# A change to a kernel

A Trainium2 kernel in raw Bass. Each change is traced through the code before it is run; then its result is given, and at the end why.

## The inputs

From the reference program:

~~~python
D_MODEL = 1024
BATCH = 1
SEQ = 1024
DEPTH = 1
DEC_BATCH = 8
DEC_SEQ = 4
PAST_LEN = 4096
PAGE_SIZE = 128
POOL_WINDOWS = (2, 4, 8, 16)
N_POOL_GROUPS = len(POOL_WINDOWS)
POOL_WIDTH = D_MODEL // 2
POOL_GROUP = POOL_WIDTH // N_POOL_GROUPS
POOL_HIST = max(POOL_WINDOWS) - 1
ATTN_GROUPS = ((128, 1), (512, 4), (2048, 16))
N_ATTN_GROUPS = len(ATTN_GROUPS)
HEAD_DIM = 64
HEADS_PER_GROUP = D_MODEL // 256
GROUP_WIDTH = HEADS_PER_GROUP * HEAD_DIM
ROPE_THETA = 10000.0
QB = 128
D_FF = 11 * D_MODEL // 4
CONV_W = 3
RMS_EPS = 1e-6
GATE_OFF = POOL_WIDTH + 3 * N_ATTN_GROUPS * GROUP_WIDTH
IN_WIDTH = GATE_OFF + 2 * D_MODEL
kernel_name = 'hybrid_pool_dilated_attn_convffn_step'
_drawn_inputs = setup_inputs
def setup_inputs(seed: int = 0) -> dict:
    key = jax.random.key(seed)
    ks = iter(jax.random.split(key, 32))
    def nrm(shape, scale):
        return scale * jax.random.normal(next(ks), shape, jnp.float32)
    wb = [min(w, PAST_LEN) for w, _ in ATTN_GROUPS]
    kvs = (DEPTH, DEC_BATCH)
    hd = (HEADS_PER_GROUP, HEAD_DIM)
    return {
        'x_prompt': nrm((BATCH, SEQ, D_MODEL), 1.0),
        'x_sample': nrm((DEC_BATCH, DEC_SEQ, D_MODEL), 1.0),
        'state_pool': nrm((DEPTH, DEC_BATCH, POOL_HIST, POOL_WIDTH), 1.0),
        'cache_k_w128': nrm(kvs + (wb[0],) + hd, 1.0),
        'cache_v_w128': nrm(kvs + (wb[0],) + hd, 1.0),
        'cache_k_w512': nrm(kvs + (wb[1],) + hd, 1.0),
        'cache_v_w512': nrm(kvs + (wb[1],) + hd, 1.0),
        'cache_k_w2048': nrm(kvs + (wb[2],) + hd, 1.0),
        'cache_v_w2048': nrm(kvs + (wb[2],) + hd, 1.0),
        'state_ffn_conv': nrm((DEPTH, DEC_BATCH, CONV_W - 1, 2 * D_FF), 1.0),
        'norm_mix_pre': 1.0 + nrm((DEPTH, D_MODEL), 0.05),
        'norm_mix_post': 1.0 + nrm((DEPTH, D_MODEL), 0.05),
        'norm_ffn_pre': 1.0 + nrm((DEPTH, D_MODEL), 0.05),
        'norm_ffn_post': 1.0 + nrm((DEPTH, D_MODEL), 0.05),
        'w_in': nrm((DEPTH, D_MODEL, IN_WIDTH), D_MODEL ** -0.5),
        'b_gate': nrm((DEPTH, 2 * D_MODEL), 0.1),
        'pool_w': nrm((DEPTH, N_POOL_GROUPS, POOL_GROUP, POOL_GROUP), POOL_GROUP ** -0.5),
        'pool_scale': 1.0 + nrm((DEPTH, POOL_WIDTH), 0.1),
        'w_branch_pool': nrm((DEPTH, POOL_WIDTH, D_MODEL), POOL_WIDTH ** -0.5),
        'w_branch_attn': nrm((DEPTH, GROUP_WIDTH, D_MODEL), GROUP_WIDTH ** -0.5),
        'w_out': nrm((DEPTH, D_MODEL, D_MODEL), D_MODEL ** -0.5),
        'ffn_w_up': nrm((DEPTH, D_MODEL, 2 * D_FF), D_MODEL ** -0.5),
        'ffn_conv_w': nrm((DEPTH, CONV_W, 2 * D_FF), CONV_W ** -0.5),
        'ffn_conv_b': nrm((DEPTH, 2 * D_FF), 0.02),
        'ffn_w_down': nrm((DEPTH, D_FF, D_MODEL), D_FF ** -0.5),
    }
def setup_inputs(seed=0):
    import zlib
    import numpy as np
    out = dict(_drawn_inputs(seed))
    spreads = {}
    factors = {'ffn_conv_b': 3.542}
    for name, (base, spread) in spreads.items():
        noise = np.random.default_rng([zlib.crc32(name.encode()), seed]).standard_normal(out[name].shape)
        drawn = base * np.exp(spread * noise) if base else spread * noise
        out[name] = __import__('jax').numpy.asarray(drawn.astype(out[name].dtype))
    for name, factor in factors.items():
        out[name] = (out[name] * factor).astype(out[name].dtype)
    return out
~~~

## The kernel

This version passes the check below. Parts that the changes do not touch are left out, as marked.

~~~python
from contextlib import ExitStack
import numpy as np
import concourse.bass as bass
from concourse import mybir
F32 = mybir.dt.float32
F32R = mybir.dt.float32r
ALU = mybir.AluOpType
ACT = mybir.ActivationFunctionType
AX_X = mybir.AxisListType.X
P = 128
D = 1024
KC = D // P
TP = 1024
NB, NT = 8, 4
TS = NB * NT
T = TP + TS
PAST = 4096
NH, DH = 4, 64
GW = NH * DH
WINDOWS = ((128, 1), (512, 4), (2048, 16))
NG = len(WINDOWS)
QKV = 3 * GW
POOLS = (2, 4, 8, 16)
PW = 512
HIST = 15
GATE = PW + NG * QKV
# ... lines 27 to 30 left out
NTILE = 9
LAST = T - P
OWN = P - TS
NBLK = 3
BW = T // NBLK
HALF, BH, HK = T // 2, T // 4, KC // 2
ORDER = (0, 4, 1, 5, 2, 6, 3, 7, 8)
# ... lines 38 to 41 left out
NU = 8
STRIDE = (1, 4, 8)
def first_token(g, u):
    return (u * P, TP // 2 * (u % 2) + u // 2, u)[g]
def has_prev(g, u):
    return (u > 0, u % 2 == 1, False)[g]
def constants():
    inv = (np.float32(10000.0) ** (-np.arange(0, DH, 2, dtype=np.float32) / np.float32(DH))).astype(np.float32)
    pos = np.concatenate([np.arange(TP), np.tile(PAST + np.arange(NT), NB)]).astype(np.float32)
    ang = (pos[:, None] * inv[None, :]).astype(np.float32)
# ... lines 52 to 58 stand in the diff
    mask[:, 0] = np.where(k >= q, 0, MASKED)
    mask[:, 1] = np.where(k <= q, 0, MASKED)
    mask[:, 2] = np.where((k <= q) & (k % 2 == q % 2), 0, MASKED)
    t = (np.arange(P) // NH % NT)[:, None]
    smask = np.zeros((P, P + NT), np.float32)
    smask[:, :P] = np.where(k >= t, 0, MASKED)
    smask[:, P:] = np.where(np.arange(NT)[None, :] <= t, 0, MASKED)
    cnt = np.ones((P, 4, 16), np.float32)
    for g, w in enumerate(POOLS):
        cnt[:, g] = w / np.minimum(np.arange(16) + 1, w)
    return {"c_ident": np.eye(P, dtype=np.float32), "c_rope": rope, "c_mask": mask, "c_smask": smask, "c_count": cnt}
def build(nc, io):
    ctx = ExitStack()
    with ctx:
# ... lines 73 to 75 left out
        def at(offset):
            place = [base + offset]
            def sb(name, shape, dt=F32):
                t = nc.alloc_sbuf_tensor_at(name, shape, dt, offset=place[0])
                place[0] += -(-4 * int(np.prod(shape[1:])) // 64) * 64
                assert place[0] <= nc.sbuf_usable_end, name
                return t
            sb.end = lambda: place[0] - base
            return sb
        sb = at(0)
# ... lines 86 to 98 left out
        PNAT = sb.end()
        pnat = sb("pnat", [HIST + TS, PW])
        sat = sb("sat", [TS, GW])
        SAT_END = sb.end()
# ... lines 103 to 114 left out
        hT_hi = sb("hT_hi", [P, KC, T], F32R)
        hT_lo = sb("hT_lo", [P, KC, T], F32R)
        V = sb.end()
        sb = at(TW)
        wv_hi = sb("wv_hi", [P, KC, GW], F32R)
        wv_lo = sb("wv_lo", [P, KC, GW], F32R)
        qw_stage = [sb(f"qw_stage{s}", [P, 2 * GW]) for s in range(4)]
        assert sb.end() <= HT
        sb = at(V)
        xnat = sb("xnat", [P, NTILE, D])
        X_END = sb.end()
        sb = at(V)
        wqk_hi = sb("wqk_hi", [P, KC, 2 * GW], F32R)
        wqk_lo = sb("wqk_lo", [P, KC, 2 * GW], F32R)
        W_END = sb.end()
        rt1 = sb("rt1", [P, 2 * GW])
        rt2 = sb("rt2", [P, 2 * GW])
        assert sb.end() <= X_END
        sb = at(X_END)
        zr = [sb(f"zr{s}", [P, 2 * GW]) for s in range(3)]
# ... lines 135 to 137 left out
        rope = sb("rope", [P, NG * NU + 1, 96])
        vsm = sb("vsm", [P, GW])
        QKV_END = sb.end()
        sb = at(W_END)
# ... lines 142 to 147 left out
        sb = at(Y)
# ... lines 149 to 151 left out
        merged = sb("merged", [P, KC, T])
        SPT = sb.end()
        sPT = sb("sPT", [P, NG, P])
        SPT_END = sb.end()
# ... lines 156 to 161 stand in the diff
        assert sb.end() <= SAT_END and sb_.end() <= SPT_END
        sb = at(Z)
        vr = [sb(f"vr{s}", [P, GW]) for s in range(10)]
        QKT = sb.end()
# ... lines 166 to 173 left out
        sb = at(PM)
# ... lines 175 to 177 left out
        sb = at(Z)
# ... lines 179 to 181 left out
        sb = at(Y)
# ... lines 183 to 188 left out
        sb = at(V)
# ... lines 190 to 201 left out
        sb = at(V)
# ... lines 203 to 213 left out
        sb = at(V)
# ... lines 215 to 220 left out
        sb = at(HT)
# ... lines 222 to 227 left out
        row = at(PNAT)("row", [P, D])
        sb = at(Z + 4 * KC * T)
# ... lines 230 to 236 left out
        sb = at(HT)
# ... lines 238 to 261 left out
        sb = at(XB + 3 * 4 * D)
# ... lines 263 to 266 left out
        sb = at(Z + 4 * KC * T)
# ... lines 268 to 272 left out
        for i, sb in ((2, at(Y)), (3, at(Z))):
# ... lines 274 to 280 left out
        sb, sb_ = at(Y + 4 * HK * T), at(Z + 4 * HK * T)
# ... lines 282 to 286 left out
        NWD, LATE = 4, 2
        DOWN = [(G, f) for G in range(3) for f in range(FC)]
        PS = ctx.enter_context(nc.psum_tensor("PS", [P, 8, 512], F32))
        zs = nc.dram_tensor("zs", (NG, TS, QKV), F32, kind="Internal").ap()
        zv = nc.dram_tensor("zv", (NG - 1, TP, GW), F32, kind="Internal").ap()
        os_ = nc.dram_tensor("os", (NG, TP, OW), F32, kind="Internal").ap()
        ats = nc.dram_tensor("ats", (TS * NH, DH), F32, kind="Internal").ap()
# ... lines 294 to 307 left out
        def rows_of(dram, g, u):
            if g == 0:
                return dram[u * P:u * P + P, :]
            if g == 1:
# ... lines 312 to 319 stand in the diff
            return x[:, k, t0:t0 + step * (P - 1) + 1:step]
        def stored(g, u):
            return u == NU - 1 if g == 0 else g == 2 or u % 2 == 1
        def keep_rows(dram, g, u):
# ... lines 324 to 335 left out
        def tile_of(n):
            return (TP, TS) if n == 8 else (n * P, P)
        def need(engine, s, count):
            if count > 0:
                engine.wait_ge(s, count)
# ... lines 341 to 354 left out
        ht_hi = [sem(f"ht_hi{n}") for n in range(2)]
        ht_done = [sem(f"ht_done{n}") for n in range(2)]
# ... lines 357 to 360 left out
        v_done = sem("v_done")
        v_ready = sem("v_ready")
        rope_part = sem("rope_part")
        rope_done = sem("rope_done")
# ... lines 365 to 368 left out
        zsm_out = sem("zsm_out")
# ... lines 370 to 418 left out
        s_step = sem("s_step")
# ... lines 420 to 459 left out
        w_sum, w_hi, w_lo, p_done, u_out, c_out = a_max, a_qkT, a_negm, a_turned, a_exp, a_out
# ... lines 461 to 470 left out
        def _(sp):
# ... lines 472 to 483 left out
            def load_qw(g, part, k):
                q, width = g * 16 + 8 * part + k, (GW, 2 * GW)[part]
                c0 = PW + g * QKV + (2 * GW, 0)[part]
# ... lines 487 to 570 left out
            sp.wait_ge(rope_done, NG * NTILE)
# ... lines 572 to 596 left out
            def load_ga(i):
                for a in range(2):
                    c0 = GATE + D + (2 * i + a) * P
# ... lines 600 to 626 left out
            def load_up(f):
                sp.wait_ge(w_lo, f * 7 + (U0 - 5))
# ... lines 629 to 633 left out
                sp.wait_ge(w_lo, f * 7 + (U0 - 2))
# ... lines 635 to 641 left out
            for i, n in enumerate(ORDER):
                t0, rows = tile_of(n)
                sp.wait_ge(o_x2, i + 1 + 2)
                sp.dma_start(x2s[t0:t0 + rows, :], xb[i % 4][0:rows, :]).then_inc(x2_out, 16)
# ... lines 646 to 663 left out
            def load_down(q):
                G, f = DOWN[q]
                slot, c0 = q % NWD, 3 * P * G
# ... lines 667 to 672 left out
                sp.dma_start(as_stage[slot][:, 0:wide], acts[f * P:f * P + P, c0:c0 + wide]).then_inc(wd_in[slot], 16)
            sp.wait_ge(w_lo, 7 * FC - 5 + U0)
# ... lines 675 to 678 left out
            sp.wait_ge(w_lo, 7 * FC - 2 + U0)
# ... lines 680 to 689 left out
            for q in range(NWD, len(DOWN)):
                load_down(q)
                if q == 8:
# ... lines 693 to 697 left out
                    sp.dma_start(xnat[0:TS, 8, :], x2s[TP:T, :]).then_inc(x_in[2], 16)
# ... lines 699 to 714 left out
        def _(pool):
            pool.memset(eps[:, :], EPS).then_inc(pool_set, 1)
            pool.wait_ge(gain_in, 16)
            for dst, src in ((mask[:, :], io["c_mask"].rearrange("p b k -> p (b k)")), (smask[:, :], io["c_smask"]), (count[:, :, :], io["c_count"]),
                             (par_a[0:16, :], io["b_gate"][0].rearrange("(j p) -> j p", p=P)),
                             (par_a[16:20, :], io["pool_scale"][0].rearrange("(j p) -> j p", p=P)),
                             (par_a[20:20 + 2 * FC, :], io["ffn_conv_b"][0].rearrange("(j p) -> j p", p=P)),
                             (par_a[20 + 2 * FC:NPAR_A, :], io["ffn_conv_w"][0, 2].rearrange("(j p) -> j p", p=P)),
# ... lines 723 to 731 stand in the diff
                    pool.dma_start(zv[g - 1, u * P:u * P + P, :], vnat[u % 4][:, :]).then_inc(vn_out[u % 4], 16)
                    if g == 2 or u >= 4:
                        r0 = u * P if g == 2 else (u - 4) * P
                        pool.dma_start(outs["v", g, "p"][0, r0:r0 + P, :], vnat[u % 4][:, :]).then_inc(vn_out[u % 4], 16)
# ... lines 736 to 742 stand in the diff
                n = g * NU + u
                pool.wait_ge(a_out, n + 1)
                pool.dma_start(rows_of(os_[g], g, u), ost[n % 4][:, :]).then_inc(ost_out[n % 4], 16)
            def sample_product(g, b):
                n = g * NB + b
                pool.wait_ge(sk_in[n % 2], 32 * (n // 2 + 1))
                k = kt[n % 2][:, 0:1, :].to_broadcast([P, NT, GW]) if g == 0 else kt[n % 2][:, :, :]
                pool.tensor_tensor(qb[n % 2][:, :, :], k, qb[n % 2][:, :, :], ALU.mult).then_inc(s_prod, 1)
# ... lines 751 to 769 left out
            pool.wait_ge(zsm_out, 32 * NG)
# ... lines 771 to 781 left out
            for i, n in enumerate(ORDER):
# ... lines 783 to 788 left out
                pool.tensor_tensor(t_sum[4][:, :, a:b], h1[:, HK:KC, a:b], t_sum[2][:, :, a:b], ALU.subtract).then_inc(t_sums, 1)
            for x, (n, b) in enumerate(((4, 0), (4, 1), (1, 0), (1, 1))):
                pool.wait_ge(t_hi_done, U0 + 5 + x)
                pool.tensor_tensor(t_lo[n][:, :, b * BH:(b + 1) * BH], t_sum[n][:, :, b * BH:(b + 1) * BH],
                                   t_hi[n][:, :, b * BH:(b + 1) * BH].bitcast(F32), ALU.subtract).then_inc(t_sums, 1)
            pool.wait_ge(o_mm, 9 + 2)
            pool.memset(chist[:, :, :], 0.0).then_inc(pool_set, 1)
            def sums(f):
                x11, x12, x21, x22 = (tw_stage[a][:, h * HK:(h + 1) * HK, :] for a in range(2) for h in range(2))
                pool.wait_ge(w_lo, f * 7 + (U0 - 1))
                pool.wait_ge(wq_in[1][0], f * 16 + (WQ0[1] + 16))
                pool.wait_ge(wq_in[1][1], f * 16 + (WQ0[1] + 16))
                pool.tensor_tensor(ws_sum[0][:, :, :], x21, x22, ALU.add).then_inc(w_sum, 1)
                pool.wait_ge(wq_in[0][0], f * 16 + (WQ0[0] + 16))
                pool.wait_ge(w_sum, f * 4 + (U0 + 1))
                pool.tensor_tensor(ws_sum[1][:, :, :], ws_sum[0][:, :, :], x11, ALU.subtract).then_inc(w_sum, 1)
                pool.tensor_tensor(ws_sum[2][:, :, :], x11, x21, ALU.subtract).then_inc(w_sum, 1)
                pool.wait_ge(w_lo, f * 7 + U0)
                pool.wait_ge(wq_in[0][1], f * 16 + (WQ0[0] + 16))
                pool.wait_ge(w_sum, f * 4 + (U0 + 2))
                pool.tensor_tensor(ws_sum[3][:, :, :], x12, ws_sum[1][:, :, :], ALU.subtract).then_inc(w_sum, 1)
# ... lines 810 to 828 left out
        def _(pe):
# ... lines 830 to 835 left out
            def turn_tile(u, tiles, n, s, bank):
                pe.wait_ge(hn_ready[u], n + 1)
                pe.wait_ge(ht_done[u], n + 1)
                for c in range(KC):
# ... lines 840 to 849 stand in the diff
                    pe.wait_ge(ht_done[0], n + 1 + 2)
# ... lines 851 to 856 stand in the diff
                last.then_inc(v_done, 1)
            def qk_slot(g, j):
                bank = (j + 1) % 2
# ... lines 860 to 871 stand in the diff
                n = g * NU + u
                pe.wait_ge(rope_done, g * NTILE + u + 2)
                need(pe, a_qkT, n)
                bank = 6 if g == 2 else 2
                if (g, u) == (2, 0):
                    pe.wait_ge(a_pT_hi, 2 * NU)
                for c in range(4):
                    last = pe.transpose(PS[:, bank, c * P:(c + 1) * P], zr[(u + 1) % 3][:, c * P:(c + 1) * P], ident[:, :])
# ... lines 880 to 882 left out
            def score_unit(g, u):
                n = g * NU + u
                pe.wait_ge(a_qkT, n + 1)
                need(pe, a_max, n)
# ... lines 887 to 949 left out
            def channels(pair, s, kc, x_hi, x_lo, free, copied, between=None, first=None):
                bank = 3 * s if first is None else first
# ... lines 952 to 961 left out
            def map_pooled(m):
                bank = (3, 0, 3, 3)[m]
# ... lines 964 to 973 left out
            pe.wait_ge(rope_done, NG * NTILE)
# ... lines 975 to 1068 left out
            def out_tile(i):
                t0, rows = tile_of(ORDER[i])
# ... lines 1071 to 1085 left out
            def turn_out(i):
                rows, bank = tile_of(ORDER[i])[1], 6 if i == 8 else 4 + 2 * (i % 2)
                pe.wait_ge(hn_ready[1], i + 1)
                pe.wait_ge(ht_done[1], i + 2 if i == 8 else i + 1)
# ... lines 1090 to 1109 left out
            def product(n, q, slot, bank, blocks=(0, 1)):
                hi, lo = RIGHT[n]
                pe.wait_ge(w_lo, q + (U0 + 1))
# ... lines 1113 to 1156 left out
            pe.wait_ge(ht_done[1], 7 + 2)
# ... lines 1158 to 1163 left out
            for G in range(3):
                tiles = [(3 * G + x, (3 * G + x) % 4, x * P) for x in range(3)]
                def part(f, n, pair, t0):
                    slot, rows = (G * FC + f) % NWD, tile_of(n)[1]
                    if n == 8:
                        passes = ((2 * TS, wd_hi), (TS, wd_lo))
# ... lines 1170 to 1193 left out
                for x, (n, pair, t0) in enumerate(late):
                    for f in range(FC - LATE, FC):
                        pe.wait_ge(wd_lo_done, G * FC + f + 1)
                        mm = part(f, n, pair, t0)
# ... lines 1198 to 1202 left out
        def _(act):
# ... lines 1204 to 1207 left out
            def split_turned(u, n):
                t0, c0 = (TP, OWN) if n == 8 else (n * P, 0)
                bank = 2 + 2 * u + 2 * (n % 2)
                act.wait_ge(ht_turned[u], n + 1 + 2)
# ... lines 1212 to 1217 stand in the diff
            act.activation(rms[:, 0, 0:1], eps[:, 0:1], ACT.Sqrt)
            def square(n):
                act.wait_ge(xr_in[n % 4], 16 * (n // 4 + 1 + (n == 8)))
                act.wait_ge(ss_done, n + 1)
# ... lines 1222 to 1225 left out
            def split_qw(g, part, k):
                width, dst = ((GW, wv_hi), (2 * GW, wqk_hi))[part]
                act.wait_ge(qw_in[k % 4], g * 64 + 16 * (2 * part + k // 4 + 1))
                if k == 0:
# ... lines 1230 to 1240 stand in the diff
            def copy_turned(g, u):
                act.wait_ge(a_turned, g * NU + u + 1)
                act.activation(qkT[u % 3][:, :, :].rearrange("p c t -> p (c t)"), PS[:, 6 if g == 2 else 2, :],
                               ACT.Copy).then_inc(a_qkT, 1)
# ... lines 1245 to 1253 left out
            def probs_out(g, u):
# ... lines 1255 to 1257 left out
                need(act, a_pv, n)
                if g == 2:
                    act.activation(PTm[:, :, P:2 * P], PS[:, 5, :].rearrange("p (h k) -> p h k", h=NH), ACT.Copy).then_inc(a_pT_lo, 1)
                else:
                    act.activation(PTm[:, 0:2, b0 * P:2 * P], PS[:, 5, :].rearrange("p (h k) -> p h k", h=2)[:, :, b0 * P:2 * P],
                                   ACT.Copy).then_inc(a_pT_lo, 1)
# ... lines 1264 to 1288 left out
            act.activation(cols[:, :], PS[:, 6, 0:NPAR_A + NPAR_B], ACT.Copy).then_inc(par_done, 1)
            def split_tw(pair, s, kc):
                act.wait_ge(tw_in[s], pair * 16 + 16)
                act.wait_ge(tp_done[s], pair)
                act.activation(tw_hi[s][:, 0:kc, :], tw_stage[s][:, 0:kc, :], ACT.Copy).then_inc(tw_hi_done, 1)
            def pool_ext(m):
# ... lines 1295 to 1305 left out
                act.activation(ptail[:, m, :], PS[:, 3 * s + 2, BW - TS - HIST:BW], ACT.Copy).then_inc(p_ext, 1)
            def pool_hi(m):
# ... lines 1308 to 1310 left out
                act.activation(zp_hi[:, :], zp[:, :], ACT.Copy).then_inc(p_hi, 1)
            def pool_scaled(m):
                act.wait_ge(p_mm, m + 1)
                if m == 0:
                    act.wait_ge(s_sum, NG * NB)
                    act.wait_ge(zsm_out, 32 * NG)
                    for s in range(3):
                        act.wait_ge(zr_out[s], zr_stored(2 * NTILE + 6 + s))
                bank = (3, 0, 3, 3)[m]
# ... lines 1320 to 1341 left out
            act.activation(pw_hi[:, :, :], pw_stage[:, :, :], ACT.Copy).then_inc(pw_split, 1)
            act.wait_ge(s_negm, 1)
            act.activation(P_[:, :], S_[:, :], ACT.Exp, bias=snm[:, 0:1], scale=SCALE, accum_out=sden[:, 0:1]).then_inc(s_exp, 1)
            for m in range(4):
# ... lines 1346 to 1350 left out
                if m == 0:
                    act.wait_ge(s_turned, 2)
                    act.activation(sPT[:, :, :].rearrange("p g k -> p (g k)"), PS[:, 7, 0:NG * P], ACT.Copy).then_inc(s_pT_out, 1)
            pool_scaled(3)
            act.wait_ge(pool_hist_t, 2)
            act.activation(pnat[:, :], PS[0:HIST + TS, 7, :], ACT.Copy).then_inc(p_nat, 1)
# ... lines 1357 to 1368 left out
            def gate_attn(j):
# ... lines 1370 to 1372 left out
                bank = 3 if j else 0
                act.activation(sga[j % 2][:, :].rearrange("p (b t) -> p b t", b=NBLK), PS[:, bank:bank + 3, 0:BW], ACT.Sigmoid,
                               bias=bgate[:, j + KC:j + KC + 1]).then_inc(sga_done, 1)
            def attn_turned(i):
                act.wait_ge(c_turned, i + 1)
                act.activation(attnT_hi[:, :, 2 * i * P:2 * (i + 1) * P].rearrange("p c (x t) -> p c x t", x=2),
                               PS[:, 7, :].rearrange("p (x c t) -> p c x t", x=2, c=2), ACT.Copy).then_inc(c_hi, 1)
            def split_wo(k):
# ... lines 1381 to 1384 left out
                act.activation(wo_hi[:, k, :], wo_stage[k][:, :], ACT.Copy).then_inc(wo_hi_done, 1)
# ... lines 1386 to 1394 left out
            act.activation(ba_hi[:, :, :], ba_stage[:, :, :], ACT.Copy).then_inc(ba_split, 1)
            attn_turned(3)
            act.wait_ge(c_turned, 4 + 1)
            act.activation(attnT_hi[:, :, TP:T], PS[:, 7, 0:2 * TS].rearrange("p (c t) -> p c t", c=2), ACT.Copy).then_inc(c_hi, 1)
# ... lines 1399 to 1408 left out
            def split_merged(i):
                t0, rows = tile_of(ORDER[i])
# ... lines 1411 to 1425 left out
            def pre_norm(i):
# ... lines 1427 to 1429 left out
                act.activation(row[0:rows, :], xb[i % 4][0:rows, :], ACT.Square, accum_out=ss[0:rows, 1, n:n + 1]).then_inc(ss_done, 1)
# ... lines 1431 to 1433 left out
            def out_turned(i):
                t0, rows = tile_of(ORDER[i])
                bank = 6 if i == 8 else 4 + 2 * (i % 2)
# ... lines 1437 to 1442 left out
                act.activation(h2_hi[:, HK:KC, t0:t0 + rows], both[:, HK:KC, 0:rows], ACT.Copy).then_inc(ht_hi[1], 1)
            def split_weights(q, slot, src):
                if not isinstance(q, int) or q >= 4:
                    act.wait_ge(p_done, q + (U0 - 3))
                act.activation(wr_hi[slot][:, :, :], src, ACT.Copy).then_inc(w_hi, 1)
# ... lines 1448 to 1453 left out
            def split_t(n, b):
                act.activation(t_hi[n][:, :, b * BH:(b + 1) * BH], t_sum[n][:, :, b * BH:(b + 1) * BH], ACT.Copy).then_inc(t_hi_done, 1)
            act.wait_ge(sum_done, KC)
            act.activation(mg_first[:, KC - 2:KC, :], merged[:, KC - 2:KC, 0:P], ACT.Copy).then_inc(mg_hi_done, 1)
            split_merged(1)
            for i in range(NTILE):
# ... lines 1460 to 1464 left out
                if i == 8:
                    act.wait_ge(o_mm, 9 + 2)
                    summed(0, 0, 2, 2)
                    act.wait_ge(ht_done[1], 6 + 2)
# ... lines 1469 to 1477 left out
            act.activation(p1[:, :, :], PS[:, 2:4, 0:BH], ACT.Copy).then_inc(u_out, 1)
            out_turned(8)
            act.wait_ge(ht_done[1], 9 + 2)
# ... lines 1481 to 1483 left out
            def split_down(q):
# ... lines 1485 to 1490 left out
                act.activation(as_hi[slot][:, 0:wide], as_stage[slot][:, 0:wide], ACT.Copy).then_inc(wd_hi_done, 1)
# ... lines 1492 to 1498 left out
            def tails(f):
                act.wait_ge(ctail_t, f)
                for a in range(2):
                    act.activation(ctail[a][:, 0:2], cext[a][:, TP:TP + 2], ACT.Copy)
                    act.activation(ctail[a][:, 2:2 + 2 * NB].rearrange("p (b t) -> p b t", t=2),
                                   cext[a][:, 2 + TP:CW_].rearrange("p (b t) -> p b t", t=6)[:, :, 4:6], ACT.Copy).then_inc(ctail_done, 1)
# ... lines 1505 to 1508 left out
            def tails_out(f):
                act.wait_ge(ctail_t, f + 1)
                act.wait_ge(cnat_out, f * 32)
                act.activation(cnat[:, :, :].rearrange("p a c -> p (a c)"), PS[0:2 + 2 * NB, 7, 0:2 * P], ACT.Copy).then_inc(cnat_done, 1)
            def up(f, r, first=False, last=False):
                if not first:
# ... lines 1515 to 1518 left out
                    act.activation(p1[:, :, :], PS[:, 2:4, 0:BH], ACT.Copy).then_inc(u_out, 1)
# ... lines 1520 to 1570 left out
        def _(dve):
            def credit(s, n):
                dve.nop().then_inc(s, n)
            credit(ht_done[0], 2)
            credit(ht_done[1], 2)
# ... lines 1576 to 1582 left out
                dve.reciprocal(rstd[:, u, lo:hi], rms[:, u, lo:hi]).then_inc(rstd_done[u], 1)
                dve.wait_ge(rstd_done[u], part)
            def scale(u, n, tiles, gain):
                dve.wait_ge(ht_turned[u], n + 1)
                dve.scalar_tensor_tensor(tiles[n % 2][:, :], xr[n % 4][:, :] if u == 0 else xnat[:, n, :], rstd[:, u, n:n + 1], gain[:, :],
# ... lines 1588 to 1598 stand in the diff
            def low_qw(g, part, k):
                width, hi, lo = ((GW, wv_hi, wv_lo), (2 * GW, wqk_hi, wqk_lo))[part]
                dve.wait_ge(qw_hi, g * 16 + 8 * part + k + 1)
                dve.tensor_tensor(lo[:, k, :], qw_stage[k % 4][:, 0:width], hi[:, k, :].bitcast(F32),
                                  ALU.subtract).then_inc(qw_lo, 1)
            def rotate(g, j):
                slot, bank, row = g * NTILE + j, (j + 1) % 2, g * NU + j - 1 if j else NG * NU
                z = PS[:, bank, :]
                dve.wait_ge(qk_done, slot + 1)
                if j >= 3:
                    need(dve, a_turned, g * NU + j - 3)
                elif g:
                    dve.wait_ge(a_turned, (g - 1) * NU + j + 6)
                if j == 3:
# ... lines 1613 to 1628 stand in the diff
                dve.wait_ge(a_scored, n + 1)
                need(dve, ost_out[n % 4], 16 * (n // 4))
                need(dve, a_pT, n)
                if n == 0:
                    dve.wait_ge(const_in, 16 * 8)
                add = mask[:, 2 * P:3 * P] if g == 2 else mask[:, lo:2 * P]
                for h in range(NH):
                    c, hh = divmod(h, 2)
                    last = dve.tensor_tensor_reduce(Pm[:, h, lo:2 * P], PS[:, 3 + hh, 2 * c * P + lo:2 * (c + 1) * P], add,
                                                    1.0, -3.0e38, ALU.add, ALU.max, ost[n % 4][:, GW + h:GW + h + 1])
                last.then_inc(a_max, 1)
                dve.wait_ge(a_max, n + 1)
                need(dve, a_exp, n)
                dve.tensor_scalar(negm[:, :], ost[n % 4][:, GW:GW + NH], -SCALE, None, ALU.mult).then_inc(a_negm, 1)
            def probs_out(g, u):
# ... lines 1644 to 1646 left out
                need(dve, a_pv, n)
# ... lines 1648 to 1688 left out
            def low_tw(pair, s, kc):
                dve.wait_ge(tw_hi_done, pair * 2 + (s + 1))
                dve.tensor_tensor(tw_lo[s][:, 0:kc, :], tw_stage[s][:, 0:kc, :], tw_hi[s][:, 0:kc, :].bitcast(F32),
                                  ALU.subtract).then_inc(tw_lo_done, 1)
            for g in range(NG):
                if g:
                    for n in range(NTILE):
                        if n < KC:
# ... lines 1697 to 1702 stand in the diff
                    beat(g, j)
                    if (g, j) != (2, 8):
                        rotate(g, j)
                    if g + 1 < NG and j < KC:
# ... lines 1707 to 1712 left out
            dve.tensor_tensor(pw_lo[:, :, :], pw_stage[:, :, :], pw_hi[:, :, :].bitcast(F32), ALU.subtract).then_inc(pw_split, 1)
            dve.memset(pext[:, 0:16], 0.0).then_inc(p_step, 1)
            dve.memset(pext[:, 16 + TP:EW].rearrange("p (b t) -> p b t", t=20)[:, :, 0:1], 0.0).then_inc(p_step, 1)
# ... lines 1716 to 1720 left out
            def pool_tile(m):
# ... lines 1722 to 1724 left out
                while w < POOLS[m]:
                    dst = bufs[0]
                    step(dve.tensor_tensor(dst[:, 2 * w - 1:EW], src[:, 2 * w - 1:EW], src[:, w - 1:EW - w], ALU.add))
                    src, bufs, w = dst, bufs[::-1], 2 * w
                step(dve.tensor_tensor(src[:, 16:32], src[:, 16:32], count[:, m, :], ALU.mult))
                low_tw(*((1, 0, KC), (1, 1, KC), (PAIR_GP, 0, KC), (PAIR_GP, 1, 4))[m])
                step(dve.scalar_tensor_tensor(zp[:, 0:TP], src[:, 16:16 + TP], 1.0 / w, pext[:, 16:16 + TP],
                                              ALU.mult, ALU.subtract))
                tail = [x[:, 16 + TP:EW].rearrange("p (b t) -> p b t", t=20)[:, :, 16:20] for x in (src, pext)]
                dve.scalar_tensor_tensor(zp[:, TP:T].rearrange("p (b t) -> p b t", t=NT), tail[0], 1.0 / w, tail[1],
                                         ALU.mult, ALU.subtract).then_inc(p_zp, 1)
            def pool_low(m):
                dve.wait_ge(p_hi, m + 1)
                dve.tensor_tensor(zp_lo[:, :], zp[:, :], zp_hi[:, :].bitcast(F32), ALU.subtract).then_inc(p_lo, 1)
            def pool_scaled(m):
                bank = (3, 0, 3, 3)[m]
                dve.wait_ge(p_out_hi, m + 1)
                dve.scalar_tensor_tensor(poolT_lo[:, m, :].rearrange("p (b t) -> p b t", b=NBLK),
# ... lines 1743 to 1749 stand in the diff
                dve.wait_ge(s_step, done[0])
            dve.wait_ge(s_rows_in, 16 * (NG * NH + 2 * NT * NH))
            sstep(dve.tensor_tensor(sq[:, 0:NT, :], snew[:, :, 0, :], srow[:, 0, 0:1, :].to_broadcast([P, NT, DH]), ALU.mult))
            sstep(dve.tensor_tensor(sq[:, NT:NT + 2, :], srow[:, 1:3, 1, :], srow[:, 1:3, 0, :], ALU.mult))
            sstep(dve.tensor_reduce(S_[:, NG * P:NK], sq[:, :, :], AX_X, ALU.add))
            sstep(dve.tensor_tensor(S_[:, NG * P:NG * P + NT], S_[:, NG * P:NG * P + NT], smask[:, P:P + NT], ALU.add))
            dve.wait_ge(s_turned, 1)
            sstep(dve.tensor_tensor(S_[:, 0:P], PS[:, 7, 0:P], smask[:, 0:P], ALU.add))
            sstep(dve.tensor_copy(S_[:, P:NG * P], PS[:, 7, P:NG * P]))
            sstep(dve.tensor_reduce(smx[:, :], S_[:, :], AX_X, ALU.max))
            dve.tensor_scalar(snm[:, :], smx[:, :], -SCALE, None, ALU.mult).then_inc(s_negm, 1)
            dve.wait_ge(s_exp, 1)
            sstep(dve.reciprocal(srd[:, :], sden[:, :]))
            sstep(dve.tensor_scalar(oacc[:, :], snew[:, 0, 1, :], P_[:, NG * P:NG * P + 1], None, ALU.mult))
            for n in range(1, NT + 2):
                v = snew[:, n, 1, :] if n < NT else srow[:, n - NT + 1, 2, :]
                sstep(dve.scalar_tensor_tensor(oacc[:, :], v, P_[:, NG * P + n:NG * P + n + 1], oacc[:, :], ALU.mult, ALU.add))
# ... lines 1767 to 1772 left out
            def gated(j, last):
# ... lines 1774 to 1778 left out
                dve.tensor_tensor(merged[:, bass.ds(j, 1), :].rearrange("p a (b t) -> p (a b) t", b=NBLK), PS[:, 3:6, 0:BW],
                                  sg[:, :].rearrange("p (b t) -> p b t", b=NBLK), ALU.mult).then_inc(merge_done, 1)
            NSTEP = 10
            def combine(n):
                done = [0]
                def step(ins):
                    ins.then_inc(c_step, 1)
                    done[0] += 1
                    dve.wait_ge(c_step, n * NSTEP + done[0])
# ... lines 1788 to 1799 left out
                for g in range(NG):
                    part = dve.tensor_tensor(cnum[:, g, :].rearrange("p (h d) -> p h d", d=DH),
# ... lines 1802 to 1818 left out
            dve.tensor_tensor(oT[:, :], PS[0:DH, 6, 2 * P:3 * P], oT[:, :], ALU.add).then_inc(s_oT, 1)
            def low_attn(i):
                dve.wait_ge(c_hi, i + 1)
                lo, hi = (x[:, :, 2 * i * P:2 * (i + 1) * P].rearrange("p c (x t) -> p c x t", x=2) for x in (attnT_lo, attnT_hi))
                dve.tensor_tensor(lo, PS[:, 7, :].rearrange("p (x c t) -> p c x t", x=2, c=2), hi.bitcast(F32),
                                  ALU.subtract).then_inc(c_lo, 1)
            def gated_attn(j):
                bank, g = 3 if j == KC - 1 else 0, sga[j % 2]
                dve.wait_ge(ba_done, j + 1)
                dve.wait_ge(sga_done, j + 1)
                dve.tensor_tensor(g[:, :].rearrange("p (b t) -> p b t", b=NBLK), PS[:, bank:bank + 3, 0:BW],
                                  g[:, :].rearrange("p (b t) -> p b t", b=NBLK), ALU.mult).then_inc(ba_used, 1)
                dve.wait_ge(ba_used, j + 1)
                dve.tensor_tensor(merged[:, j, :], merged[:, j, :], g[:, :], ALU.add).then_inc(sum_done, 1)
# ... lines 1833 to 1838 left out
            dve.tensor_scalar(oacc[:, :], oacc[:, :], srd[:, 0:1], None, ALU.mult).then_inc(s_oT, 1)
# ... lines 1840 to 1844 left out
            dve.tensor_tensor(ba_lo[:, :, :], ba_stage[:, :, :], ba_hi[:, :, :].bitcast(F32), ALU.subtract).then_inc(ba_split, 1)
            low_attn(3)
            dve.wait_ge(c_hi, 4 + 1)
            dve.tensor_tensor(attnT_lo[:, :, TP:T], PS[:, 7, 0:2 * TS].rearrange("p (c t) -> p c t", c=2),
                              attnT_hi[:, :, TP:T].bitcast(F32), ALU.subtract).then_inc(c_lo, 1)
# ... lines 1850 to 1855 left out
            def low_first(lo, hi, part):
                dve.wait_ge(mg_hi_done, part)
                dve.tensor_tensor(mg_lo[:, lo:hi, 0:P], merged[:, lo:hi, 0:P], mg_first[:, lo:hi, :].bitcast(F32),
                                  ALU.subtract).then_inc(mg_done, 1)
# ... lines 1860 to 1871 left out
            def low_merged(i):
                t0, rows = tile_of(ORDER[i])
                dve.wait_ge(mg_hi_done, i + 2)
                dve.tensor_tensor(mg_lo[:, :, t0:t0 + rows], merged[:, :, t0:t0 + rows], mg_hi[i % 2][:, :, 0:rows].bitcast(F32),
                                  ALU.subtract).then_inc(mg_done, 1)
            def residual(i):
# ... lines 1878 to 1882 left out
                dve.scalar_tensor_tensor(row[0:rows, :], PS[0:rows, 2 * (i % 2):2 * (i % 2) + 2, :].rearrange("p b n -> p (b n)"),
                                         prstd[0:rows, 0, n:n + 1], gpost[0:rows, :], ALU.mult, ALU.mult).then_inc(o_step, 1)
                dve.wait_ge(o_step, i * 2 + 2)
                dve.wait_ge(x_in[i % 4], 16 * (i // 4 + 1))
                dve.tensor_tensor(xb[i % 4][0:rows, :], xb[i % 4][0:rows, :], row[0:rows, :], ALU.add).then_inc(o_x2, 1)
            def renorm(i):
# ... lines 1889 to 1893 left out
                dve.scalar_tensor_tensor(row[0:rows, :], xb[i % 4][0:rows, :], rstd[0:rows, 1, n:n + 1], gb2[0:rows, :],
                                         ALU.mult, ALU.mult).then_inc(hn_ready[1], 1)
            steps = [0]
            def out_turned(i):
                t0, rows = tile_of(ORDER[i])
                bank = 6 if i == 8 else 4 + 2 * (i % 2)
                front = min(max(HALF - t0, 0), rows)
                dve.wait_ge(ht_hi[1], i + 1)
# ... lines 1902 to 2028 left out
            def gated_up(i, x):
# ... lines 2030 to 2032 left out
                need = i * 16
# ... lines 2034 to 2127 left out
~~~

## The check

Each version is built for the chip and then run in the instruction-level simulator with its race detector on. The run must end, and the outputs must be finite and agree with the reference within bounds. A version can fail by a data race, a semaphore race, a deadlock, NaN or inf, wrong values, a read of memory that it has not written, or a refusal by the build. The simulator fills memory that was never written with NaN and refuses most reads of bytes that still belong to an earlier tile.

## Change 1, to the kernel above

~~~diff
--- before.py
+++ after.py
@@ -52,7 +52,7 @@
     cos, sin = np.cos(ang).astype(np.float32), np.sin(ang).astype(np.float32)
     both = np.concatenate([cos, -sin, sin], axis=1)
     rows = np.stack([first_token(g, u) + STRIDE[g] * np.arange(P) for g in range(NG) for u in range(NU)]
-                    + [np.arange(LAST, T)])
+                    + [np.tile(np.arange(TP, T), P // TS)])
     rope = np.ascontiguousarray(both[rows].transpose(1, 0, 2))
     q, k = np.arange(P)[:, None], np.arange(P)[None, :]
     mask = np.zeros((P, 3, P), np.float32)
@@ -156,6 +156,7 @@
         sct = sb("sct", [P, NG, P])
         srow = sb("srow", [P, NG, 3, DH])
         snew = sb("snew", [P, NT, 2, DH])
+        smp = [at(SAT_END)("smp0", [P, HK, 2 * TS], F32R), sb("smp1", [P, HK, 2 * TS], F32R)]
         assert QKV_END <= Z
         sb, sb_ = at(PNAT), at(SPT)
         vnat = [sb(f"vnat{s}", [P, GW]) for s in range(3)] + [sb_("vnat3", [P, GW])]
@@ -312,8 +313,6 @@
                 return dram.rearrange("(n p r) c -> n r p c", p=P, r=4)[u % 2, u // 2]
             return dram.rearrange("(p r) c -> r p c", r=8)[u]
         def tokens(x, g, u, k):
-            if u == NU:
-                return x[:, k, LAST:T]
             t0, step = first_token(g, u), STRIDE[g]
             if step == 1:
                 return x[:, k, t0:t0 + P]
@@ -723,9 +722,12 @@
                              (par_b[:, :], io["ffn_conv_w"][0, 0:2].rearrange("a (j p) -> (a j) p", p=P))):
                 pool.dma_start(dst, src).then_inc(const_in, 16)
             def store_v(g, u):
-                pool.wait_ge(v_ready, g * NTILE + u + 1)
+                if u < NU:
+                    pool.wait_ge(v_ready, g * NU + u + 1)
+                else:
+                    pool.wait_ge(s_step, 2 * g + 2)
                 if u == NU:
-                    pool.dma_start(zs[g, :, 2 * GW:QKV], vsm[OWN:P, :]).then_inc(zsm_out, 16)
+                    pool.dma_start(zs[g, :, 2 * GW:QKV], vsm[0:TS, :]).then_inc(zsm_out, 16)
                 elif g == 0:
                     pool.dma_start(outs["v", 0, "p"][0], vr[u][:, :]).then_inc(v_out, 16)
                 else:
@@ -736,7 +738,7 @@
             def store_qk(g, j):
                 pool.wait_ge(rope_done, g * NTILE + j + 1)
                 if j == 0:
-                    pool.dma_start(zs[g, :, 0:2 * GW], zr[0][OWN:P, :]).then_inc(zsm_out, 16)
+                    pool.dma_start(zs[g, :, 0:2 * GW], zr[0][0:TS, :]).then_inc(zsm_out, 16)
                 else:
                     pool.dma_start(keep_rows(outs["k", g, "p"][0], g, j - 1), zr[j % 3][:, GW:2 * GW]).then_inc(zr_out[j % 3], 16)
             def store_attn(g, u):
@@ -840,10 +842,15 @@
                     last = pe.transpose(PS[:, bank + c // 4, (c % 4) * P:(c % 4 + 1) * P],
                                         tiles[s][:, c * P:(c + 1) * P], ident[:, :])
                 last.then_inc(ht_turned[u], 1)
+            def sample_rows(bank, w_hi, w_lo, width, k):
+                passes = (((2 * TS, smp[k // HK][:, k % HK, :], w_hi), (TS, smp[k // HK][:, k % HK, 0:TS], w_lo)))
+                for i, (rows, x, w) in enumerate(passes if k < KC - 1 else passes[::-1]):
+                    last = pe.matmul(PS[0:rows, bank, 0:width], x, w[:, k, :], start=(k == 0 and i == 0), stop=(k == KC - 1 and i == 1))
+                return last
             def v_slot(g, n):
                 bank = n % 2
                 if n >= 2:
-                    pe.wait_ge(v_ready, g * NTILE + n - 1)
+                    pe.wait_ge(v_ready, g * NU + n - 1)
                 else:
                     need(pe, rope_done, g * NTILE - 1 + n)
                 if g == 0:
@@ -851,6 +858,9 @@
                 for k in range(KC):
                     if n == 0:
                         pe.wait_ge(qw_lo, g * 16 + k + 1)
+                    if n == NU:
+                        last = sample_rows(bank, wv_hi, wv_lo, GW, k)
+                        continue
                     for i, (x, w) in enumerate(((hT_hi, wv_hi), (hT_hi, wv_lo), (hT_lo, wv_hi))):
                         last = pe.matmul(PS[:, bank, 0:GW], tokens(x, 0, n, k), w[:, k, :],
                                          start=(k == 0 and i == 0), stop=(k == KC - 1 and i == 2))
@@ -860,12 +870,16 @@
                 if j >= 2:
                     pe.wait_ge(rope_done, g * NTILE + j - 1)
                 else:
-                    pe.wait_ge(v_ready, g * NTILE + 8 + j)
+                    pe.wait_ge(v_ready, g * NU + 8)
+                    if j:
+                        pe.wait_ge(s_step, 2 * g + 2)
                 for k in range(KC):
                     if j == 0:
                         pe.wait_ge(qw_lo, g * 16 + 8 + k + 1)
+                        last = sample_rows(bank, wqk_hi, wqk_lo, 2 * GW, k)
+                        continue
                     for i, (x, w) in enumerate(((hT_hi, wqk_hi), (hT_hi, wqk_lo), (hT_lo, wqk_hi))):
-                        last = pe.matmul(PS[:, bank, :], tokens(x, g, j - 1 if j else NU, k), w[:, k, :],
+                        last = pe.matmul(PS[:, bank, :], tokens(x, g, j - 1, k), w[:, k, :],
                                          start=(k == 0 and i == 0), stop=(k == KC - 1 and i == 2))
                 last.then_inc(qk_done, 1)
             def turn_unit(g, u):
@@ -1212,6 +1226,10 @@
                 act.activation(hT_hi[:, :, t0:t0 + P - c0],
                                PS[:, bank:bank + 2, :].rearrange("p b (c t) -> p (b c) t", t=P)[:, :, c0:P],
                                ACT.Copy).then_inc(ht_hi[u], 1)
+                if n == 8:
+                    for h in range(2):
+                        act.activation(smp[h][:, :, 0:TS], PS[:, bank + h, :].rearrange("p (c t) -> p c t", t=P)[:, :, c0:P],
+                                       ACT.Copy).then_inc(ht_hi[u], 1)
             act.dma_start(ident[:, :], io["c_ident"]).then_inc(ident_in, 16)
             act.dma_start(gb[:, :], io["norm_mix_pre"][0].partition_broadcast(P)).then_inc(gain_in, 16)
             act.wait_ge(pool_set, 1)
@@ -1230,11 +1248,9 @@
                     need(act, (v_done, qk_done)[part], g * NTILE)
                 act.activation(dst[:, k, :], qw_stage[k % 4][:, 0:width], ACT.Copy).then_inc(qw_hi, 1)
             def copy_v(g, n):
+                if n == NU:
+                    return
                 act.wait_ge(v_done, g * NTILE + n + 1)
-                if n == NU:
-                    need(act, zsm_out, 32 * g)
-                    act.activation(vsm[:, :], PS[:, n % 2, 0:GW], ACT.Copy).then_inc(v_ready, 1)
-                    return
                 if g:
                     need(act, vn_out[n % 4], vn_stored(g, n))
                 act.activation((vnat[n % 4] if g else vr[n])[:, :], PS[:, n % 2, 0:GW], ACT.Copy).then_inc(v_ready, 1)
@@ -1588,11 +1604,16 @@
                                          ALU.mult, ALU.mult).then_inc(hn_ready[u], 1)
             def low(u, n):
                 t0, c0 = (TP, OWN) if n == 8 else (n * P, 0)
-                dve.wait_ge(ht_hi[u], n + 1)
+                dve.wait_ge(ht_hi[u], n + 3 if n == 8 else n + 1)
                 bank = 2 + 2 * u + 2 * (n % 2)
-                dve.tensor_tensor(hT_lo[:, :, t0:t0 + P - c0],
+                last = dve.tensor_tensor(hT_lo[:, :, t0:t0 + P - c0],
                                   PS[:, bank:bank + 2, :].rearrange("p b (c t) -> p (b c) t", t=P)[:, :, c0:P],
-                                  hT_hi[:, :, t0:t0 + P - c0].bitcast(F32), ALU.subtract).then_inc(ht_done[u], 1)
+                                  hT_hi[:, :, t0:t0 + P - c0].bitcast(F32), ALU.subtract)
+                if n == 8:
+                    for h in range(2):
+                        last = dve.tensor_tensor(smp[h][:, :, TS:2 * TS], PS[:, bank + h, :].rearrange("p (c t) -> p c t", t=P)[:, :, c0:P],
+                                                 smp[h][:, :, 0:TS].bitcast(F32), ALU.subtract)
+                last.then_inc(ht_done[u], 1)
             def norm(n):
                 reciprocals(0, n + 1, n, n + 1)
                 scale(0, n, hn, gb)
@@ -1613,16 +1634,32 @@
                     dve.wait_ge(zsm_out, 32 * (g + 1))
                 need(dve, zr_out[j % 3], zr_stored(slot - 3))
                 need(dve, rope_done, slot)
-                dve.tensor_tensor(rt1[:, :].rearrange("p (h c) -> p h c", c=32), z.rearrange("p (h c) -> p h c", c=32),
-                                  rope[:, row:row + 1, 0:32].to_broadcast([P, 16, 32]), ALU.mult).then_inc(rope_part, 1)
+                rows = P if j else 2 * TS
+                z, t1, t2 = z[0:rows], rt1[0:rows, :], rt2[0:rows, :]
+                dve.tensor_tensor(t1.rearrange("p (h c) -> p h c", c=32), z.rearrange("p (h c) -> p h c", c=32),
+                                  rope[0:rows, row:row + 1, 0:32].to_broadcast([rows, 16, 32]), ALU.mult).then_inc(rope_part, 1)
                 halves = z.rearrange("p (h a c) -> p h a c", a=2, c=32)
-                rot = rt2[:, :].rearrange("p (h a c) -> p h a c", a=2, c=32)
+                rot = t2.rearrange("p (h a c) -> p h a c", a=2, c=32)
                 for a in range(2):
                     dve.tensor_tensor(rot[:, :, a, :], halves[:, :, 1 - a, :],
-                                      rope[:, row:row + 1, 32 + 32 * a:64 + 32 * a].to_broadcast([P, 8, 32]),
+                                      rope[0:rows, row:row + 1, 32 + 32 * a:64 + 32 * a].to_broadcast([rows, 8, 32]),
                                       ALU.mult).then_inc(rope_part, 1)
-                dve.wait_ge(rope_part, 3 * (slot + 1))
-                dve.tensor_tensor(zr[j % 3][:, :], rt1[:, :], rt2[:, :], ALU.add).then_inc(rope_done, 1)
+                parts = 3 * (slot + 1) + 2 * (g + (j > 0))
+                dve.wait_ge(rope_part, parts)
+                if j:
+                    dve.tensor_tensor(zr[j % 3][:, :], t1, t2, ALU.add).then_inc(rope_done, 1)
+                    return
+                dve.tensor_tensor(zr[0][0:rows, :], t1, t2, ALU.add).then_inc(rope_part, 1)
+                dve.wait_ge(rope_part, parts + 1)
+                dve.tensor_copy(rt1[0:TS, :], zr[0][TS:rows, :]).then_inc(rope_part, 1)
+                dve.wait_ge(rope_part, parts + 2)
+                dve.tensor_tensor(zr[0][0:TS, :], zr[0][0:TS, :], rt1[0:TS, :], ALU.add).then_inc(rope_done, 1)
+            def sample_values(g):
+                dve.wait_ge(v_done, (g + 1) * NTILE)
+                need(dve, zsm_out, 32 * g)
+                dve.tensor_copy(vsm[0:TS, :], PS[TS:2 * TS, NU % 2, 0:GW]).then_inc(s_step, 1)
+                dve.wait_ge(s_step, 2 * g + 1)
+                dve.tensor_tensor(vsm[0:TS, :], PS[0:TS, NU % 2, 0:GW], vsm[0:TS, :], ALU.add).then_inc(s_step, 1)
             def maxima(g, u):
                 n = g * NU + u
                 lo = 0 if has_prev(g, u) else P
@@ -1697,6 +1734,7 @@
                             low_qw(g, 1, n)
                         if n % 2 and n < NU:
                             beat(g - 1, 9 + n // 2)
+                sample_values(g)
                 for j in range(NTILE):
                     if (g, j) == (2, 8):
                         rotate(g, j)
@@ -1743,7 +1781,7 @@
                                          PS[:, bank:bank + 3, 0:BW], pscale[:, m:m + 1],
                                          poolT_hi[:, m, :].rearrange("p (b t) -> p b t", b=NBLK).bitcast(F32),
                                          ALU.mult, ALU.subtract).then_inc(p_out_lo, 1)
-            done = [0]
+            done = [2 * NG]
             def sstep(ins):
                 ins.then_inc(s_step, 1)
                 done[0] += 1
~~~

### Trace

1. Hunks in order.
 - `rope` row block 24 becomes positions TP..T-1 tiled 4 times.
 - New F32R buffers `smp0` (at `SAT_END`) and `smp1` (after `snew`), each [128, 4, 64], 1024 bytes.
 - `tokens` loses its `NU` case.
 - Pool: `store_v` counts `v_ready` by `g * NU`, or `s_step` for u = 8. `vsm` and `zr[0]` are stored from rows 0:32.
 - PE: `sample_rows` is added and used in v slot 8 and qk slot 0, with waits renumbered.
 - ACT: two `smp` copies for tile 8 (`ht_hi`), and `copy_v(g, 8)` returns.
 - DVE: `low` waits n+3 for n = 8 and writes the `smp` low halves. `rotate` has a 64-row form for j = 0. `sample_values` is new and called before the j loop. `done = [2 * NG]`.

2. Contents of `smp`. For n = 8, `c0 = OWN = 96`. `PS[:, bank + h, :]` viewed as [128, 4, 128] and cut at 96:128 gives chunks 4h..4h+3, shape [128, 4, 32]. The read is `smp[k // HK][:, k % HK, :]` with HK = 4, so k = 0, 3, 4, 7 read (0,0), (0,3), (1,0), (1,3). Columns 0:32 hold high parts and 32:64 low parts. Shapes and chunks agree.

3. Ordering for `smp`. `ht_hi[0]` receives 8 increments for tiles 0..7 and three for tile 8, giving 11. `low(0, 8)` waits 8 + 3 = 11, so both copies have landed before DVE subtracts. The `ht_done[0]` increment moved to the last of three DVE operations; ScalarE and VectorE queues are strict FIFO, and the passing code already puts one increment after a run (`last.then_inc(a_max, 1)`). `ht_done[0]` ends at 2 + 9 = 11. `v_slot(0, 8)` waits `n + 1 + 2` = 11, and every later `smp` read follows it on PE. Is bank 2 read by ACT and DVE together? The wait on 11 excludes it.

4. `sample_rows` flags. At k = 0, i = 0, 64 output rows are written with start. By the Trainium skill's PSUM page, this first matmul clears `has_written` in the bank over quadrants 0 and 1 and overwrites. Then 32 rows with `w_lo` accumulate in quadrant 0. For k = 7 the order is reversed, so the 64-row product comes last with stop. Rows 0:32 hold hi·hi + hi·lo, rows 32:64 hold lo·hi: the same three products as before. The extra parentheses around `passes` still leave a two-element tuple. Widths of 256 and 512 fit a bank; operands are F32R on both sides.

5. `v_ready`: 8 per group now. `v_slot(g, n)` reuses the bank of n-2, whose copy gives g*8 + n-1: for n = 2, g*8+1; for n = 8, g*8+7, slot 6 copied. Slots 0 and 1 need the rotations of j = 7 and 8 of the previous group, g*9-1 and g*9. `qk_slot(g, 0)` uses bank 1, last used by v slot 7: g*8+8 covers it. `qk_slot(g, 1)` uses bank 0, last used by v slot 8, read by `sample_values`: `s_step` 2g+2 covers it. `store_v` waits g*8+u+1, right for u < 8. Left-out `v_ready` waits cannot be read.

6. `sample_values`. It waits `v_done` (g+1)*9, then `zsm_out` 32*g. Could this last wait hang? `rotate(g-1, 3)` already waited `32 * (g + 1)` with g-1, which is 32*g, so it is met. The copy reads `PS[32:64, 0, 0:256]` into `vsm[0:32]`; one PSUM input and a legal start. After `s_step` 2g+1, the add takes `PS[0:32]` and `vsm[0:32]`: one PSUM input, as VectorE requires. Pool stores after 2g+2. For g = 0, 1, 2 the totals are 2, 4, 6, and `done = [2 * NG]` starts the softmax chain at 6.

7. Can DVE deadlock there? PE must reach v slot 8 of g. It needs `v_ready` from ACT, `qw_lo` k+1 at n = 0, and scoring work of g-1 served by DVE's `beat(g - 1, 9 + n // 2)`, n = 1, 3, 5, 7, before `sample_values`. DVE's following `rotate(g, 0)` waits for a qk slot that PE finishes after v slot 8. The intervening `beat(g, 0)` now comes after the wait. PE's own interleaving is left out, but its v loop should close before its j = 0 beat as on DVE. No cycle appears in the printed lines.

8. ACT's removed waits, `v_done` g*9+9 and `zsm_out` 32*g. They guarded slot 8's read of bank 0 and the write of `vsm`, which ACT no longer makes. The next weight overwrite has its own wait, `need(act, (v_done, qk_done)[part], g * NTILE)`. `pool_scaled` still waits `zsm_out` 32*NG.

9. `rotate` j = 0. `rows` = 64, bank 1, rope row 24. Partition p takes position TP + p % 32, so the high row and its low row share angles; rotation is linear, so summing afterwards is right. Counts: g = 0, j = 0 waits 3, then 4, then 5. For j = 1: 6 + 2 = 8 = 5 + 3. Slot 8: 27 + 2 = 29. g = 1, j = 0: 30 + 2 = 32 = 29 + 3. g = 2, j = 0: slot 18, 57 + 4 = 61; before it 54 + 4 = 58, plus 3 is 61. Last slot 26: 81 + 6 = 87, equal to 27*3 + 3*2.

10. Hazards inside j = 0. `rt1[0:32]` is overwritten by the copy of `zr[0][32:64]` after `parts + 1`, when the add reading `t1` is done. The last add waits `parts + 2`; both inputs start at partition 0. `rope_done` is incremented once, at the end, so Pool, PE and the next slot's `need(dve, rope_done, slot)` see finished data. Old readers of `zr[0]`: `a_turned` (g-1)*8+6 covers unit 5, the last to use slot 0. PSUM rows 64:128 are never read.

11. Stores: `vsm[0:TS, :]` and `zr[0][0:TS, :]` go to `zs[g]`, 32 rows in token order, same as rows 96:128 before. `rotate(g, 3)` still waits both before overwriting `zr[0]`.

12. Space. `pnat` (2048) and `sat` (1024) end at `SAT_END`; the later `row` at `PNAT` spans 4096 bytes, exactly through `smp0`'s 1024. `row` is written only in the output norm phase, after the last `smp` read in `qk_slot(2, 0)`. `smp1` follows `snew`, beyond `sPT` and `vnat3`. Whether another tensor lives at `SAT_END` early, or one placed at `Z` reaches `smp1`, lies in left-out lines and cannot be decided.

13. Weighing. Every printed count, bank and shape agrees. No certain fault was found. The riskiest new access is the `smp` memory, shared placement unseen; in ordering, the riskiest is PE overwriting bank 0 after v slot 8, closed by `pe.wait_ge(s_step, 2 * g + 2)`. The forecast is a pass, with an address overlap showing as a race as the main alternative.

Verdict before the run: it passes the check (chance of passing: 80 in 100).

### Result

The version passed the check.

## Why change 1 passed

A near version failed with a semaphore race:

~~~text
SemaphoreRace: DVE (I-10674) increments semaphore 136:v_ready from 17 to 18 and is not ordered after Pool (I-1218)'s wait for it >= 17, which can be met by Activation (I-8950) (incremented it to 17) and also by this update: on hardware the wait may pass after either.
~~~

From that version to this one:

~~~diff
--- before.py
+++ after.py
@@ -723,5 +723,8 @@
                 pool.dma_start(dst, src).then_inc(const_in, 16)
             def store_v(g, u):
-                pool.wait_ge(v_ready, g * NTILE + u + 1)
+                if u < NU:
+                    pool.wait_ge(v_ready, g * NU + u + 1)
+                else:
+                    pool.wait_ge(s_step, 2 * g + 2)
                 if u == NU:
                     pool.dma_start(zs[g, :, 2 * GW:QKV], vsm[0:TS, :]).then_inc(zsm_out, 16)
@@ -848,5 +851,5 @@
                 bank = n % 2
                 if n >= 2:
-                    pe.wait_ge(v_ready, g * NTILE + n - 1)
+                    pe.wait_ge(v_ready, g * NU + n - 1)
                 else:
                     need(pe, rope_done, g * NTILE - 1 + n)
@@ -868,5 +871,7 @@
                     pe.wait_ge(rope_done, g * NTILE + j - 1)
                 else:
-                    pe.wait_ge(v_ready, g * NTILE + 8 + j)
+                    pe.wait_ge(v_ready, g * NU + 8)
+                    if j:
+                        pe.wait_ge(s_step, 2 * g + 2)
                 for k in range(KC):
                     if j == 0:
@@ -1654,6 +1659,6 @@
                 need(dve, zsm_out, 32 * g)
                 dve.tensor_copy(vsm[0:TS, :], PS[TS:2 * TS, NU % 2, 0:GW]).then_inc(s_step, 1)
-                dve.wait_ge(s_step, g + 1)
-                dve.tensor_tensor(vsm[0:TS, :], PS[0:TS, NU % 2, 0:GW], vsm[0:TS, :], ALU.add).then_inc(v_ready, 1)
+                dve.wait_ge(s_step, 2 * g + 1)
+                dve.tensor_tensor(vsm[0:TS, :], PS[0:TS, NU % 2, 0:GW], vsm[0:TS, :], ALU.add).then_inc(s_step, 1)
             def maxima(g, u):
                 n = g * NU + u
@@ -1777,5 +1782,5 @@
                                          poolT_hi[:, m, :].rearrange("p (b t) -> p b t", b=NBLK).bitcast(F32),
                                          ALU.mult, ALU.subtract).then_inc(p_out_lo, 1)
-            done = [NG]
+            done = [2 * NG]
             def sstep(ins):
                 ins.then_inc(s_step, 1)
~~~

The easiest place to break was the hand-over of sample values, because their producer moved from ACT to DVE. In the passing version `copy_v` returns at `n == NU`, so ACT raises `v_ready` 8 times per group, and no other engine raises it. `sample_values` raises `s_step` twice, to `2 * g + 2`. `store_v` and `qk_slot` wait on the semaphore of the producer they need.

The near version ended `sample_values` with `.then_inc(v_ready, 1)`. There Pool's `g * NTILE + u + 1` gives 17 for g = 1, u = 7, the message's wait. Before group 1 the count is 9. ACT's eighth copy makes 17 and DVE's add 18. DVE waits for `v_done` 18, but PE's slot 8 needed only `v_ready` 16, so slot 7's copy may still be missing. DVE's increment could then be the seventeenth, and Pool would store `vnat[3]` early. `qk_slot(1, 0)`, waiting `g * NTILE + 8 + j`, had the same ambiguity over bank 1. The deciding rule comes from the message: a wait must not be one that can be met by an increment that it counts and also, in its place, by another that is not ordered after the wait. Now Pool waits for 16, which only ACT's copies can supply.

Since `s_step` now rises twice per group, `dve.wait_ge(s_step, 2 * g + 1)` and `done = [2 * NG]` match it.

On a chip. No chip run of this version is shown, and a pass in the simulator leaves that open.

The trace in hindsight. The forecast was right. Step 5 decided it, pairing each `v_ready` threshold with a copied slot and bank 0 with `s_step`; step 6 checked the `s_step` totals 2, 4, 6, and step 9 the rotation counts up to 87, which recount correctly. The gap is that step 5 counted thresholds without asking which engines raise `v_ready`, the exact point of the near version's failure; steps 6 and 8 supply the facts, DVE on `s_step` and ACT returning, without drawing the conclusion. Step 5 left unseen `v_ready` waits open, step 7 leaned on PE interleaving that "is left out", and step 12 on unseen placement. The pass settles these for the simulator only.

To carry over. When one producer of a counted series moves to another engine, list every engine that increments the semaphore, and check that each wait can be met only by the increments it means; otherwise give the moved producer a semaphore that it alone raises and rebase every count.
